# A change to a kernel

A Trainium2 kernel in Tile. Each change is traced through the code before it is run; then its result is given, and at the end why.

## The inputs

From the reference program:

~~~python
D_MODEL = 1024
BATCH = 1
SEQ = 512
DEPTH = 2
BLOCK = 128
HEAD_DIM = 64
N_HEADS_FOX = 16
N_HEADS_DIL = 16
WIDTH_FOX = N_HEADS_FOX * HEAD_DIM
WIDTH_DIL = N_HEADS_DIL * HEAD_DIM
DIL_PATTERNS = ((128, 1), (512, 4), (2048, 16))
N_HEADS_RET = 4
RET_QK_DIM = 256
RET_V_DIM = 512
RET_CHUNK = 128
ROT_BASE = 10000.0
EPS = 1e-6
NEG = -1e30
N_EVEN = (DEPTH + 1) // 2
N_ODD = DEPTH // 2
EVEN_IN = 4 * WIDTH_FOX + N_HEADS_FOX + 4 * WIDTH_DIL
EVEN_MIX = WIDTH_FOX + WIDTH_DIL
ODD_IN = 2 * N_HEADS_RET * RET_QK_DIM + 2 * N_HEADS_RET * RET_V_DIM
ODD_MIX = N_HEADS_RET * RET_V_DIM
kernel_name = "hybrid_fox_dilated_retention_trunk"
f32 = jnp.float32
_drawn_inputs = setup_inputs
def setup_inputs(seed: int = 0) -> dict:
    key = jax.random.key(seed)
    ks = jax.random.split(key, 12)
    x = jax.random.normal(ks[0], (BATCH, SEQ, D_MODEL), f32)
    even_norm = 1.0 + 0.02 * jax.random.normal(ks[1], (N_EVEN, D_MODEL), f32)
    even_w_in = jax.random.normal(ks[2], (N_EVEN, D_MODEL, EVEN_IN), f32) * D_MODEL ** -0.5
    even_b_f = jax.random.uniform(ks[3], (N_EVEN, N_HEADS_FOX), f32, 1.0, 5.0)
    even_w_out = jax.random.normal(ks[4], (N_EVEN, EVEN_MIX, D_MODEL), f32) * EVEN_MIX ** -0.5
    odd_norm = 1.0 + 0.02 * jax.random.normal(ks[5], (N_ODD, D_MODEL), f32)
    odd_w_in = jax.random.normal(ks[6], (N_ODD, D_MODEL, ODD_IN), f32) * D_MODEL ** -0.5
    odd_w_out = jax.random.normal(ks[7], (N_ODD, ODD_MIX, D_MODEL), f32) * ODD_MIX ** -0.5
    final_norm = 1.0 + 0.02 * jax.random.normal(ks[8], (D_MODEL,), f32)
    return {"x": x, "even_norm": even_norm, "even_w_in": even_w_in, "even_b_f": even_b_f,
            "even_w_out": even_w_out, "odd_norm": odd_norm, "odd_w_in": odd_w_in,
            "odd_w_out": odd_w_out, "final_norm": final_norm}
def setup_inputs(seed=0):
    import zlib
    import numpy as np
    out = dict(_drawn_inputs(seed))
    spreads = {}
    factors = {'even_norm': 6.559,
     'final_norm': 8.992,
     'odd_norm': 8.0,
     'odd_w_in': 2.768,
     'odd_w_out': 2.772}
    for name, (base, spread) in spreads.items():
        noise = np.random.default_rng([zlib.crc32(name.encode()), seed]).standard_normal(out[name].shape)
        drawn = base * np.exp(spread * noise) if base else spread * noise
        out[name] = __import__('jax').numpy.asarray(drawn.astype(out[name].dtype))
    for name, factor in factors.items():
        out[name] = (out[name] * factor).astype(out[name].dtype)
    return out
~~~

## The kernel

This version passes the check below. Parts that the changes do not touch are left out, as marked.

~~~python
from contextlib import ExitStack
import numpy as np
import concourse.bass as bass
from concourse import mybir
from concourse._compat import with_exitstack
F32 = mybir.dt.float32
F32R = mybir.dt.float32r
AF = mybir.ActivationFunctionType
ALU = mybir.AluOpType
PSUM = bass.MemoryType.PSUM
P = 128
S = 512
D = 1024
KT = D // P
NT = S // P
EPS = 1e-6
# ... lines 17 to 19 left out
MASKED = 1e30
OFF = (0, 128, 384, 768)
OFFT = (0, 512, 896, 1152)
TRI = 1280
def _tables():
    p = np.arange(P)[:, None]
    g = np.arange(S)[None, :]
    ident = np.eye(P, dtype=np.float32)
    d = p - g + 384
    mult = ((d >= 0) & (d <= 128)).astype(np.int64)
    mult += (d >= 0) & (d % 4 == 0)
    mult += (d >= 0) & (d % 16 == 0)
    dil = np.where(mult > 0, -np.log(np.maximum(mult, 1).astype(np.float64)), MASKED).astype(np.float32)
    causal = np.where(np.arange(P)[None, :] <= p, 0.0, MASKED).astype(np.float32)
    half = 128
    inv = (np.float32(1.0) / (np.float32(10000.0) ** np.linspace(0.0, 1.0, half, dtype=np.float32))).astype(np.float32)
# ... lines 36 to 49 stand in the diff
    keep = ctx.enter_context(tc.tile_pool(name="keep", bufs=1))
    wp = ctx.enter_context(tc.tile_pool(name="wp", bufs=3))
    sm = ctx.enter_context(tc.tile_pool(name="sm", bufs=4))
    pp = ctx.enter_context(tc.tile_pool(name="pp", bufs=3, space=PSUM))
    ps_s = ctx.enter_context(tc.tile_pool(name="ps_s", bufs=2, space=PSUM))
    ps_t = ctx.enter_context(tc.tile_pool(name="ps_t", bufs=2, space=PSUM))
    ps_o = ctx.enter_context(tc.tile_pool(name="ps_o", bufs=1, space=PSUM))
    def r32(ap):
        return ap.bitcast(F32)
    xres = keep.tile([P, NT, D], F32, name="xres")
    xT = keep.tile([P, 2, KT, S], F32R, name="xT")
    xsrc = x[0].rearrange("(t p) d -> p t d", p=P)
    ident = keep.tile([P, P], F32, name="ident")
    dma(out=ident, in_=ident_d)
    dma(out=xres[:, 0, :], in_=xsrc[:, 0, :])
# ... lines 65 to 67 left out
    def norm_gain(g_row, pool_, tag):
        g = pool_.tile([P, D], F32, tag=tag, name="gain")
        dma(out=g, in_=g_row.partition_broadcast(P))
        return g
    def rstd_of(v):
        sd = sm.tile([P, 1], F32, tag="sd", name="sd")
        act.activation(sd, v, AF.Sqrt)
        r = sm.tile([P, 1], F32, tag="rs", name="rs")
        dve.reciprocal(r, sd)
        e = sm.tile([P, 1], F32, tag="re", name="re")
        dve.scalar_tensor_tensor(e, r, v, r, ALU.mult, ALU.mult)
        dve.tensor_scalar(e, e, -0.5, 1.5, ALU.mult, ALU.add)
        dve.tensor_tensor(r, r, e, ALU.mult)
        return r
    def row_scale(t, junk):
# ... lines 83 to 85 left out
        dve.tensor_scalar(v, ss, 1.0 / D, EPS, ALU.mult, ALU.add)
        return rstd_of(v)
    H = D // 2
    def half_stats(st, t, c, junk):
        ss = sm.tile([P, 1], F32, tag="ss", name="ss")
        act.activation(junk, xres[:, t, c * H:(c + 1) * H], AF.Square, accum_out=ss)
        v = sm.tile([P, 1], F32, tag="var", name="var")
        dve.tensor_scalar(v, ss, 1.0 / D, st["v"] if c else EPS, ALU.mult, ALU.add)
        st["v"] = v
        if c:
            st["r"] = rstd_of(v)
    def rms(t, gain, dst):
        dve.scalar_tensor_tensor(dst, xres[:, t, :], row_scale(t, dst), gain, ALU.mult, ALU.mult)
    def split(hi, lo, src, scale=1.0):
        act.activation(hi, src, AF.Copy, scale=scale)
        if scale == 1.0:
            dve.tensor_tensor(lo, src, r32(hi), ALU.subtract)
        else:
            dve.scalar_tensor_tensor(lo, src, scale, r32(hi), ALU.mult, ALU.subtract)
    def transpose_tile(t, xn):
        for q in range(2):
            ps = ps_t.tile([P, 4, P], F32, tag="t", name="ps_xt")
            for k in range(4):
                kt = 4 * q + k
# ... lines 110 to 129 stand in the diff
                l4 = l.rearrange("p k (two f) -> p k two f", two=2)
# ... lines 131 to 152 stand in the diff
                h, l = weights()
                for b in range(2):
                    for k in range(4):
                        kt = kc * 4 + k
                        cs = slice(b * P, (b + 1) * P)
                        three(ps[b], h[:, k, cs], l[:, k, cs], xT[:, 0, kt, :], xT[:, 1, kt, :],
                              kt == 0, kt == KT - 1)
                        if kt == KT - 1:
                            done(b, ps[b])
# ... lines 162 to 168 stand in the diff
            for o in range(NT if by_tile else 2):
                if not by_tile:
                    ws.append(weights())
                for i in range(2 if by_tile else NT):
                    t, kc = (o, i) if by_tile else (i, o)
                    h, l = ws[kc]
                    for k in range(4):
                        kt = kc * 4 + k
                        ts_ = slice(t * P, (t + 1) * P)
                        three(ps[t // 2][:, t % 2, :], xT[:, 0, kt, ts_], xT[:, 1, kt, ts_], h[:, k, :], l[:, k, :],
                              kt == 0 and t % 2 == 0, kt == KT - 1 and t % 2 == 1)
                        if kt == KT - 1 and t % 2 == 1:
                            done(t // 2, ps[t // 2])
                        yield 1.5 * MM
# ... lines 183 to 189 stand in the diff
            for k in range(nk):
                h, l = ws[k // 2]
                yh, yl = y(k // 2)
                ts_ = slice(t * P, (t + 1) * P)
                three(ps, yh[:, k % 2, ts_], yl[:, k % 2, ts_], h[:, k % 2, :], l[:, k % 2, :], k == 0, k == nk - 1)
                if k == nk - 1:
                    xr = xres[:, t, cq * 512:(cq + 1) * 512]
                    dve.tensor_tensor(xr, ps, xr, ALU.add)
                    if by_tile:
                        by_tile(t, cq)
                yield 3 * MM
        def work():
            if by_tile is None:
                for cq in range(2):
                    ws = [weights() for _ in range(nc_)]
                    for t in range(NT):
                        yield from one(t, cq, ws)
            else:
                ws = [[weights() for _ in range(nc_)] for cq in range(2)]
                for t in range(NT):
# ... lines 210 to 215 stand in the diff
        flow = (c for f in fillers for c in f[1])
        for i, step in enumerate(steps):
            step()
            share = upto[i] if upto else (i + 1) / n
            while spent < total * share - 0.3:
                c = next(flow, None)
                if c is None:
                    break
                spent += c
        for _ in flow:
            pass
    win, win1 = even_w_in[0], odd_w_in[0]
# ... lines 228 to 245 stand in the diff
        qp = l0.enter_context(tc.tile_pool(name="qp", bufs=5))
        gp = l0.enter_context(tc.tile_pool(name="gp", bufs=2))
        ap_ = l0.enter_context(tc.tile_pool(name="ap", bufs=4))
        dil = cst.tile([P, S], F32, name="dil")
        causal = cst.tile([P, P], F32, name="causal")
        bf = cst.tile([32, 1], F32, name="bf")
        pool.memset(bf, 0.0)
        def load_constants():
            dma(out=dil, in_=dil_d)
            dma(out=causal, in_=causal_d)
            dma(out=bf[0:16, :], in_=even_b_f.rearrange("o h -> h o"))
        c_th = cst.tile([P, NT, 16], F32, name="c_th")
        c_dram = l0.enter_context(tc.tile_pool(name="cdram", bufs=1, space=bass.MemoryType.DRAM)).tile(
            [16, S], F32, name="c_dram")
        def forget_gates():
            c_hs = ap_.tile([16, S], F32, tag="bias", name="c_hs", bufs=3)
            raw = cst.tile([P, KT, 16], F32, name="fw")
            dma(out=raw, in_=win[:, 4096:4112].rearrange("(k p) c -> p k c", p=P))
            hl = cst.tile([P, KT, 32], F32R, name="fwhl")
            split(hl[:, :, 0:16], hl[:, :, 16:32], raw)
            pf = pp.tile([P, S], F32, tag="p", name="pfa")
            for kt in range(KT):
                pe.matmul(pf[0:32, :], lhsT=hl[:, kt, :], rhs=xT[:, 0, kt, :], start=kt == 0, stop=False)
                pe.matmul(pf[0:16, :], lhsT=hl[:, kt, 0:16], rhs=xT[:, 1, kt, :], start=False, stop=kt == KT - 1)
            z = ap_.tile([32, S], F32, tag="cs", name="fz", bufs=2)
            act.activation(z, pf[0:32, :], AF.Identity, bias=bf, scale=1.0)
            zt = ps_t.tile([P, NT, 32], F32, tag="t", name="ps_zt")
            for t in range(NT):
                pe.transpose(zt[:, t, :], z[:, t * P:(t + 1) * P], ident[0:32, 0:32])
            def tl(n):
                return sm.tile([P, NT * 16], F32, tag="fgate", name=n, bufs=6)
            zz = tl("f_z")
            zz3 = zz.rearrange("p (t h) -> p t h", t=NT)
            dve.tensor_copy(zz3, zt[:, :, 16:32])
            dve.tensor_tensor(zz3, zt[:, :, 0:16], zz3, ALU.add)
            nz = tl("f_nz")
            dve.tensor_scalar(nz, zz, -1.0, None, ALU.mult)
# ... lines 283 to 308 left out
            zero = ap_.tile([16, S], F32, tag="cs", name="zero16", bufs=2)
# ... lines 310 to 316 left out
        def evac_k(store):
            def done(b, ps):
                ka = qp.tile([P, S], F32R, tag="k", name="ka", bufs=6)
                kb = qp.tile([P, S], F32R, tag="k", name="kb", bufs=6)
                kl = qp.tile([P, S], F32R, tag="kl", name="kl", bufs=1)
                split(ka, kl, ps)
                dma(out=r32(kb[64:128, :]), in_=r32(kl[64:128, :]))
                dma(out=r32(kb[0:64, :]), in_=r32(ka[64:128, :]))
                dma(out=r32(ka[64:128, :]), in_=r32(kl[0:64, :]))
                store.extend([ka, kb])
            return done
        def evac_q(store):
            def done(b, ps):
                qa = qp.tile([P, 2, S], F32R, tag="q", name="qa")
                qb = qp.tile([P, 2, S], F32R, tag="q", name="qb")
                split(qa[:, 0, :], qa[:, 1, :], ps, scale=-0.125)
                dma(out=r32(qb[64:128, :, :]), in_=r32(qa[64:128, :, :]))
                dma(out=r32(qb[0:64, 0, :]), in_=r32(qa[64:128, 1, :]))
                dma(out=r32(qb[0:64, 1, :]), in_=r32(qa[64:128, 0, :]))
                dma(out=r32(qa[64:128, 0, :]), in_=r32(qa[0:64, 1, :]))
                dma(out=r32(qa[64:128, 1, :]), in_=r32(qa[0:64, 0, :]))
                store.extend([qa, qb])
            return done
        def evac_v(store):
            def done(b, ps):
                if b == 0:
                    store.append(gp.tile([P, NT, 4, P], F32R, tag="v", name="v"))
                src = ps.rearrange("p t (h d) -> p t h d", d=64)
                vv = store[0][:, 2 * b:2 * b + 2]
                split(vv[:, :, 0::2, 0:64], vv[:, :, 0::2, 64:128], src[:, :, 0::2, :])
                split(vv[:, :, 1::2, 64:128], vv[:, :, 1::2, 0:64], src[:, :, 1::2, :])
            return done
        def evac_gate(store):
            def done(b, ps):
                if b == 0:
                    store.append(gp.tile([P, 2, S], F32, tag="gate", name="gate"))
                dve.tensor_copy(store[0][:, b, :], ps)
                if b == 1:
                    act.activation(store[0], store[0], AF.Silu)
            return done
        def softmax_block(hs, i):
# ... lines 358 to 363 left out
            st = sm.tile([P, 3], F32, tag="st", name="st", bufs=8)
# ... lines 365 to 371 left out
        def transpose_block(hs, j):
# ... lines 373 to 376 left out
            th = ap_.tile([P, n], F32R, tag=f"pth{j}", name="pth", bufs=1)
# ... lines 378 to 380 left out
        def pv_block(hs, j):
# ... lines 382 to 385 left out
            th, tl = hs["pt"][j]
            pe.matmul(po[:, j * P:S], lhsT=v, rhs=th[:, 0:n], start=(j == 0), stop=False)
            pe.matmul(po[:, j * P:S], lhsT=v, rhs=tl[:, 0:n], start=False, stop=(j == NT - 1))
        def finish_head(hs):
            g, (pair, e), po = hs["g"], divmod(hs["hd"], 2), hs["o"]
            if e == 0:
                g["y"] = ap_.tile([P, S], F32, tag="y", name="y", bufs=1)
                g["tmp"] = ap_.tile([P, S], F32, tag="tmp", name="tmp", bufs=1)
# ... lines 394 to 396 left out
            y, tmp = g["y"], g["tmp"]
# ... lines 398 to 401 left out
                pool.tensor_tensor(y, y, g["gate"][0][:, pair, :], ALU.mult)
                split(g["yh"][:, pair, :], g["yl"][:, pair, :], y)
        def fox_bias(head):
            made = {}
            def make(i):
                if "cs" not in made:
                    made["cs"] = ap_.tile([P, S], F32, tag="cs", name="cs", bufs=2)
# ... lines 409 to 411 left out
                pool.tensor_scalar(row[:, 0:n], made["cs"][:, 0:n], 1.0, c_th[:, i, head:head + 1],
                                   ALU.mult, ALU.add)
# ... lines 414 to 419 left out
        for kind in ORDER:
            j = sum(g["kind"] == kind for g in G)
            if kind == "D":
                base, bias, h0, r0 = [4112 + 1024 * i + 256 * j for i in range(4)], dil_bias, 0, 1024 + 256 * j
            else:
                base, bias, h0, r0 = [1024 * i + 256 * j for i in range(4)], fox_bias, 4 * j, 256 * j
            g = dict(kind=kind, q=[], k=[], v=[], gate=[], r0=r0, heads=[])
            cq, ck, cv, cg = base
            g["proj"] = [proj_tokens(win, cv, evac_v(g["v"]), by_tile=not G),
                         proj_features(win, ck, evac_k(g["k"])), proj_features(win, cq, evac_q(g["q"]))]
            g["gproj"] = proj_features(win, cg, evac_gate(g["gate"]))
            for hd in range(4):
                make, get = bias(h0 + hd)
                g["heads"].append(dict(g=g, hd=hd, make=make, bias=get, p={}, pt={}))
            G.append(g)
        heads = [h for g in G for h in g["heads"]]
        def gates():
            forget_gates()
            yield 6.0
        def last_tile(t, c):
            if t == 0 and c == 0:
                late["gain1"] = norm_gain(odd_norm[0], qp, "q")
            if c == 0:
                late["xn"] = qp.tile([P, D], F32, tag="q", name="xn")
            xn = late["xn"]
            half_stats(late, t, c, ap_.tile([P, H], F32, tag="cs", name="junk", bufs=2))
            hs = slice(c * H, (c + 1) * H)
            pool.tensor_tensor(xn[:, hs], xres[:, t, hs], late["gain1"][:, hs], ALU.mult)
            if c:
                for h in range(2):
                    hs = slice(h * H, (h + 1) * H)
                    act.activation(xn[:, hs], xn[:, hs], AF.Copy, scale=late["r"])
                transpose_tile(t, xn)
        def out_of(*js, by_tile=None):
            return out_proj(lambda i: (G[js[i]]["yh"], G[js[i]]["yl"]), even_w_out[0], [G[j]["r0"] for j in js], by_tile)
        outs = {n: out_of(*js) for n, js in OUTS.items()}
        last_out = out_of(7, by_tile=last_tile)
        order = []
        for n in range(8):
            f = []
            if n == ORDER.index("F") - 1:
                f.append(([], gates(), 6.0))
            nxt = G[n + 1]["proj"] if n < 7 else []
            f.append(G[n]["gproj"])
            f += nxt[:1]
            f += [outs[n]] if n in outs else []
# ... lines 466 to 473 stand in the diff
                if ahead < 4 * len(heads):
                    heads[ahead // 4]["make"](3 - ahead % 4)
                if hn < len(heads):
                    hs = heads[hn]
                    hs["q"], hs["k"] = hs["g"]["q"][hs["hd"]], hs["g"]["k"][hs["hd"]]
                    hs["v"] = hs["g"]["v"][0]
                    softmax_block(hs, 3 - k)
                if 0 <= hn - 1 < len(heads):
                    transpose_block(heads[hn - 1], k)
                    if k:
                        pv_block(heads[hn - 1], k - 1)
                if k == 0 and hn >= 2:
                    pv_block(heads[hn - 2], 3)
                    finish_head(heads[hn - 2])
            return go
        warm = pp.tile([P, P], F32, tag="p", name="warm")
        for _ in range(WARM):
# ... lines 491 to 499 stand in the diff
            xn = [qp.tile([P, D], F32, tag="q", name="xn") for _ in range(NT)]
            def begin(t):
                r = row_scale(t, wp.tile([P, D], F32, tag="wl", name="junk"))
                pool.tensor_tensor(xn[t], xres[:, t, :], gain0, ALU.mult)
                return r
            rms(0, gain0, xn[0])
            for t in range(1, NT):
                r = begin(t)
                if t == 1:
                    split_next()
                dve.tensor_scalar(xn[t], xn[t], r, None, ALU.mult)
                transpose_tile(t - 1, xn[t - 1])
                if t == 2:
                    split_next()
            transpose_tile(NT - 1, xn[NT - 1])
        for f in G[0]["proj"]:
            for _ in f[1]:
                pass
        for n in range(8):
            steps = [step(hn, k) for hn in range(4 * n, 4 * n + 4) for k in range(4)]
            if n == 7:
                steps += [step(32, k) for k in range(4)] + [step(33, 0)]
            interleave(steps, order[n])
        for _ in last_out[1]:
# ... lines 524 to 571 stand in the diff
            if j == 0:
                r["a"] = (hp.tile([P, TRI], F32R, tag="ah", name="ah"), hp.tile([P, TRI], F32R, tag="al", name="al"))
            ps = ps_s.tile([P, S], F32, tag="s", name="ps_a")
# ... lines 575 to 583 stand in the diff
            for j in range(i + 1):
                c = OFFT[j] + (i - j) * P
                three(po, ah[:, c:c + P], al[:, c:c + P], vh[:, j, :], vl[:, j, :], j == 0, j == i)
            stt = sm.tile([P, 6], F32, tag="bn", name="bn")
            dve.bn_stats(stt, po)
# ... lines 589 to 598 stand in the diff
                r["y"] = (hp.tile([P, 4, S], F32R, tag="y1h", name="y1h"), hp.tile([P, 4, S], F32R, tag="y1l", name="y1l"))
            pt = ps_t.tile([P, 4, P], F32, tag="t", name="ps_yt")
            for k in range(4):
                pe.transpose(pt[:, k, :], r["yn", i][:, k * P:(k + 1) * P], ident)
# ... lines 603 to 621 stand in the diff
                pool.tensor_tensor(xg, xres[:, t, 0:H], gain[:, 0:H], ALU.mult)
                return
            act.activation(o[:, 0:H], xg, AF.Copy, scale=late["r"])
# ... lines 625 to 640 stand in the diff
            pass
_INS = ['x', 'even_norm', 'even_w_in', 'even_b_f', 'even_w_out', 'odd_norm', 'odd_w_in', 'odd_w_out', 'final_norm']
_OUTS = [((1, 512, 1024), 'float32')]
def kernel(**inputs):
    import numpy as _np
    import concourse.bacc as _bacc
    import concourse.tile as _tile
    from concourse import mybir as _mybir
    from concourse.bass_utils import run_bass_kernel_spmd as _run
    nc = _bacc.Bacc("TRN2", target_bir_lowering=False, num_devices=1)
    arrays, args = {}, []
    named = [(name, _np.ascontiguousarray(inputs[name])) for name in _INS] + list(_tables().items())
    for name, a in named:
        arrays[f"in_{name}_dram"] = a
        args.append(nc.dram_tensor(f"in_{name}_dram", a.shape, _mybir.dt.from_np(a.dtype), kind="ExternalInput").ap())
    for i, (shape, dtype) in enumerate(_OUTS):
        dt = _mybir.dt.from_np(_np.dtype(dtype))
        args.append(nc.dram_tensor(f"out_{i}_dram", shape, dt, kind="ExternalOutput").ap())
# ... lines 659 to 664 left out
~~~

## The check

Each version is built for the chip and then run in the instruction-level simulator with its race detector on. The run must end, and the outputs must be finite and agree with the reference within bounds. A version can fail by a data race, a semaphore race, a deadlock, NaN or inf, wrong values, a read of memory that it has not written, or a refusal by the build. The simulator fills memory that was never written with NaN and refuses most reads of bytes that still belong to an earlier tile. Tile gives a tile its slot at its first write; tiles of one tag take their slots in the order in which the code first writes them, while other ready work may be reordered; a deadlock over slots is found when the kernel is built.

## Change 1, to the kernel above

~~~diff
--- before.py
+++ after.py
@@ -36,14 +36,15 @@
     ang = (np.arange(S, dtype=np.float32)[None, :] * inv[:, None]).astype(np.float32)
     rot = np.stack([np.cos(ang.astype(np.float64)), np.sin(ang.astype(np.float64))], axis=1).astype(np.float32)
     lg = np.log1p(-np.power(np.float32(2.0), np.float32(-5.0) - np.arange(4, dtype=np.float32))).astype(np.float32)
-    rel = (g - p).astype(np.float64)
-    dec = np.where(rel[:, None, :] >= 0,
-                   np.exp(lg.astype(np.float64)[None, :, None] * np.maximum(rel, 0.0)[:, None, :]),
-                   0.0) / 16.0
-    return {"ident": ident, "dil": dil, "causal": causal, "rot": rot, "dec": dec.astype(np.float32)}
+    pos = (np.arange(NT)[None, :] * P + p).astype(np.float64)
+    l64 = lg.astype(np.float64)[None, :, None]
+    ret = np.stack([np.exp(-l64 * pos[:, None, :]) / 16.0, EPS * np.exp(-2.0 * l64 * pos[:, None, :])], axis=1)
+    upper = (np.arange(P)[None, :] >= p).astype(np.float32)
+    return {"ident": ident, "dil": dil, "causal": causal, "rot": rot,
+            "ret": ret.reshape(P, 8 * NT).astype(np.float32), "upper": upper}
 @with_exitstack
 def trunk(ctx: ExitStack, tc, x, even_norm, even_w_in, even_b_f, even_w_out,
-          odd_norm, odd_w_in, odd_w_out, final_norm, ident_d, dil_d, causal_d, rot_d, dec_d, out):
+          odd_norm, odd_w_in, odd_w_out, final_norm, ident_d, dil_d, causal_d, rot_d, ret_d, upper_d, out):
     nc = tc.nc
     pe, act, dve, pool = nc.tensor, nc.scalar, nc.vector, nc.gpsimd
     dma = nc.sync.dma_start
@@ -110,20 +111,46 @@
                 pe.transpose(ps[:, k, :], xn[:, kt * P:(kt + 1) * P], ident)
             dst = xT[:, :, 4 * q:4 * q + 4, t * P:(t + 1) * P]
             split(dst[:, 0], dst[:, 1], ps)
-    plan, loaded, ready, late = [], [], [], {}
-    def load_next():
-        if plan:
-            src, de = plan.pop(0)
-            raw = wp.tile([P, src.shape[0] // P, src.shape[1]], F32, tag="raw", name="w_raw")
-            dma(out=raw, in_=src.rearrange("(k p) c -> p k c", p=P))
-            loaded.append((raw, de))
-    def split_next():
-        if loaded:
-            raw, de = loaded.pop(0)
-            shape = list(raw.shape)
-            wpool = late["wpool"] if de is None else wp
-            h = wpool.tile(shape, F32R, tag="wh", name="w_h")
-            l = wpool.tile(shape, F32R, tag="wl", name="w_l")
+    loads, ready, late = [], [], {}
+    todo = []
+    issued = [0]
+    LOOK = 2
+    def plain_split(raw, shape, de, tiles):
+        h, l = tiles(shape) if tiles else (wp.tile(shape, F32R, tag="wh", name="w_h"),
+                                           wp.tile(shape, F32R, tag="wl", name="w_l"))
+        if de:
+            r = raw.rearrange("p k (f two) -> p k two f", two=2)
+            h4 = h.rearrange("p k (two f) -> p k two f", two=2)
+            l4 = l.rearrange("p k (two f) -> p k two f", two=2)
+            for e in range(2):
+                split(h4[:, :, e], l4[:, :, e], r[:, :, e])
+        else:
+            n = shape[1] // 2
+            for i in range(2):
+                sl = slice(i * n, (i + 1) * n)
+                split(h[:, sl], l[:, sl], raw[:, sl])
+        return h, l
+    def add_chunks(chunks):
+        for c in chunks:
+            if c[0] == "quad":
+                add_quad(*c[1:])
+                continue
+            src, de, tiles = c
+            slot = {}
+            loads.append((src, slot, None))
+            shape = [P, src.shape[0] // P, src.shape[1]]
+            todo.append((len(loads), lambda slot=slot, shape=shape, de=de, tiles=tiles:
+                         plain_split(slot.pop("raw"), shape, de, tiles)))
+    def add_quad(q11, q12, q21, q22, de):
+        sl = [{} for _ in range(4)]
+        base = len(loads)
+        for q, t in ((q11, sl[0]), (q12, sl[1]), (q22, sl[3]), (q21, sl[2])):
+            loads.append((q, t, "quad"))
+        st = {}
+        sub = ALU.subtract
+        def sp(raw):
+            h = wp.tile([P, 4, 256], F32R, tag="wh", name="w_h")
+            l = wp.tile([P, 4, 256], F32R, tag="wl", name="w_l")
             if de:
                 r = raw.rearrange("p k (f two) -> p k two f", two=2)
                 h4 = h.rearrange("p k (two f) -> p k two f", two=2)
@@ -131,22 +158,58 @@
                 for e in range(2):
                     split(h4[:, :, e], l4[:, :, e], r[:, :, e])
             else:
-                n = shape[1] // 2
-                for i in range(2):
-                    sl = slice(i * n, (i + 1) * n)
-                    split(h[:, sl], l[:, sl], raw[:, sl])
-            ready.append((h, l))
-        load_next()
+                split(h, l, raw)
+            return h, l
+        def o_b11():
+            st["t1"] = sl[1]["raw"]
+            st["t3"] = wp.tile([P, 4, 256], F32, tag="raw", name="t3")
+            return sp(sl[0]["raw"])
+        def o_t1():
+            pool.tensor_tensor(st["t3"], sl[3]["raw"], st["t1"], sub)
+            pool.tensor_tensor(st["t1"], st["t1"], sl[0]["raw"], sub)
+            return sp(st["t1"])
+        def o_t2():
+            pool.tensor_tensor(st["t1"], sl[3]["raw"], st["t1"], sub)
+            return sp(st["t1"])
+        def o_t4():
+            pool.tensor_tensor(st["t1"], sl[2]["raw"], st["t1"], sub)
+            return sp(st["t1"])
+        todo.append((base + 1, o_b11))
+        todo.append((base + 3, o_t1))
+        todo.append((base + 3, o_t2))
+        todo.append((base + 3, lambda: sp(sl[3]["raw"])))
+        todo.append((base + 3, lambda: sp(st["t3"])))
+        todo.append((base + 4, lambda: sp(sl[2]["raw"])))
+        todo.append((base + 4, o_t4))
+    at = [0]
+    def load_upto(n):
+        while issued[0] < min(n, len(loads)):
+            src, slot, kind = loads[issued[0]]
+            issued[0] += 1
+            shape = [P, src.shape[0] // P, src.shape[1]]
+            if kind:
+                raw = late["quads"].tile(shape, F32, tag="raw4", name="w_raw")
+            else:
+                raw = wp.tile(shape, F32, tag="raw", name="w_raw")
+            dma(out=raw, in_=src.rearrange("(k p) c -> p k c", p=P))
+            slot["raw"] = raw
+    def split_next():
+        if at[0] < len(todo):
+            need, fn = todo[at[0]]
+            at[0] += 1
+            load_upto(need)
+            ready.append(fn())
+            load_upto(todo[min(at[0] + LOOK - 1, len(todo) - 1)][0])
     def weights():
         split_next()
         return ready.pop(0)
     MM = 0.216
-    def three(ps, ah, al, bh, bl, first, last):
-        pe.matmul(ps, lhsT=ah, rhs=bh, start=first, stop=False)
-        pe.matmul(ps, lhsT=ah, rhs=bl, start=False, stop=False)
-        pe.matmul(ps, lhsT=al, rhs=bh, start=False, stop=last)
+    def three(ps, ah, al, bh, bl, first, last, more=False):
+        pe.matmul(ps, lhsT=ah, rhs=bh, start=first, stop=False, skip_group_check=more)
+        pe.matmul(ps, lhsT=ah, rhs=bl, start=False, stop=False, skip_group_check=more)
+        pe.matmul(ps, lhsT=al, rhs=bh, start=False, stop=last, skip_group_check=more)
     def proj_features(w, c0, done, deinterleave=False):
-        chunks = [(w[kc * 512:(kc + 1) * 512, c0:c0 + 256], deinterleave) for kc in range(2)]
+        chunks = [(w[kc * 512:(kc + 1) * 512, c0:c0 + 256], deinterleave, None) for kc in range(2)]
         def work():
             ps = [pp.tile([P, S], F32, tag="p", name=f"pf{b}") for b in range(2)]
             for kc in range(2):
@@ -162,7 +225,7 @@
                         yield 3 * MM
         return chunks, work(), 48 * MM
     def proj_tokens(w, c0, done, by_tile=False):
-        chunks = [(w[kc * 512:(kc + 1) * 512, c0:c0 + 256], False) for kc in range(2)]
+        chunks = [(w[kc * 512:(kc + 1) * 512, c0:c0 + 256], False, None) for kc in range(2)]
         def work():
             ps = [pp.tile([P, 2, 256], F32, tag="p", name=f"pt{b}") for b in range(2)]
             ws = [weights() for _ in range(2)] if by_tile else []
@@ -183,7 +246,8 @@
         return chunks, work(), 48 * MM
     def out_proj(y, w, rows, by_tile=None):
         nc_, nk = len(rows), 2 * len(rows)
-        chunks = [(w[r:r + 256, cq * 512:(cq + 1) * 512], None if by_tile and nc_ * cq + i > 2 else False)
+        chunks = [(w[r:r + 256, cq * 512:(cq + 1) * 512], False,
+                   (lambda shape: late["own"](shape)) if by_tile and nc_ * cq + i > 2 else None)
                   for cq in range(2) for i, r in enumerate(rows)]
         def one(t, cq, ws):
             ps = pp.tile([P, 512], F32, tag="p", name="po")
@@ -210,6 +274,59 @@
                     for cq in range(2):
                         yield from one(t, cq, ws[cq])
         return chunks, work(), 24 * nk * MM
+    def proj_quad(w, cols, done, features=False, deinterleave=False):
+        q = [[w[kc * 512:(kc + 1) * 512, c:c + 256] for c in cols] for kc in range(2)]
+        chunks = [("quad", q[0][0], q[0][1], q[1][0], q[1][1], deinterleave)]
+        def x_op(name, hl, kt, o):
+            if name == "S3":
+                a, t0 = xT[:, hl, kt, :], 1
+            elif name[0] == "S":
+                a, t0 = late["xS"][:, "124".index(name[1]), hl, kt, :], 0
+                return a if o is None else a[:, o * P:(o + 1) * P]
+            else:
+                a, t0 = xT[:, hl, 4 * (int(name[2]) - 1) + kt, :], int(name[1]) - 1
+            a = a.rearrange("p (t c) -> p t c", c=P)[:, t0::2, :]
+            return a if o is None else a[:, o, :]
+        def product(ps, name, start, stop):
+            h, l = weights()
+            for o in range(2):
+                for kt in range(4):
+                    f, g = start and o == 0 and kt == 0, stop and o == 1 and kt == 3
+                    if features:
+                        os_ = slice(o * P, (o + 1) * P)
+                        dst = ps[:, o, :].rearrange("p (t c) -> p t c", c=P)
+                        if name in ("S1", "S2", "S4"):
+                            dst = ps[:, o, :]
+                        three(dst, h[:, kt, os_], l[:, kt, os_],
+                              x_op(name, 0, kt, None), x_op(name, 1, kt, None), f, g, not start)
+                    else:
+                        three(ps[:, o, :], x_op(name, 0, kt, o), x_op(name, 1, kt, o), h[:, kt, :], l[:, kt, :],
+                              f, g, not start)
+                    yield 1.5 * MM
+        def work():
+            def region(name):
+                return pp.tile([P, 2, 256], F32, tag="p", name=name)
+            def kept(ps, name):
+                c = late["t2k"](name)
+                act.activation(c, ps, AF.Copy)
+                return c
+            X, Y = region("qx"), region("qy")
+            yield from product(X, "A11", True, True)
+            p1 = kept(X, "p1")
+            yield from product(Y, "S1", True, True)
+            p5 = kept(Y, "p5")
+            yield from product(X, "S2", False, True)
+            u2 = kept(X, "u2")
+            yield from product(Y, "S4", False, True)
+            done(0, 1, Y, u2)
+            yield from product(X, "S3", False, True)
+            done(1, 1, X, p5)
+            Z = region("qz")
+            yield from product(Z, "A12", True, True)
+            done(0, 0, Z, p1)
+            yield from product(X, "A22", False, True)
+            done(1, 0, X, None)
+        return chunks, work(), 84 * MM
     def interleave(steps, fillers, upto=None):
         total = sum(f[2] for f in fillers)
         spent, n = 0.0, len(steps)
@@ -228,18 +345,24 @@
     R = []
     for hd in range(4):
         r = dict(hd=hd)
-        qk = [proj_features(win1, c0 + 256 * hd, lambda b, ps, r=r, n=n: late["rotate"](r, n)(b, ps), True)
-              for n, c0 in (("k", 1024), ("q", 0))]
-        v, g = ([proj_tokens(win1, c0 + 512 * hd + 256 * c, lambda b, ps, r=r, n=n, c=c: late[n](r, c)(b, ps),
-                             by_tile=hd == 0 and n == "v" and c == 0)
-                 for c in range(2)] for n, c0 in (("v", 2048), ("g", 4096)))
-        r["proj"] = v + g + qk if hd == 0 else qk + g + v
+        kq = proj_quad(win1, (1024 + 256 * hd, 256 * hd),
+                       lambda th, ch, a, b, r=r: late["rotate"](r, th, ch, a, b), True, True)
+        v0 = 2048 + 512 * hd
+        if hd == 0:
+            v = [proj_tokens(win1, v0 + 256 * c, lambda b, ps, r=r, c=c: late["v"](r, c)(b, ps), by_tile=c == 0)
+                 for c in range(2)]
+        else:
+            v = [proj_quad(win1, (v0, v0 + 256), lambda th, ch, a, b, r=r: late["vq"](r, th, ch, a, b))]
+        g0 = 4096 + 512 * hd
+        r["g"] = proj_quad(win1, (g0, g0 + 256), lambda th, ch, a, b, r=r: late["g"](r, th, ch, a, b))
+        r["proj"] = v + [kq] if hd == 0 else [kq] + v
         r["out"] = out_proj(lambda i, r=r: [z[:, 2 * i:2 * i + 2] for z in r["y"]], odd_w_out[0],
                             [512 * hd, 512 * hd + 256],
                             by_tile=(lambda t, c: late["final"](t, c)) if hd == 3 else None)
         R.append(r)
-    fillers1 = R[0]["proj"] + [f for n in range(4) for f in (([R[n - 1]["out"]] if n else [])
-                                                             + (R[n + 1]["proj"] if n < 3 else []))] + [R[3]["out"]]
+    fill1 = [[R[n]["g"]] + ([R[n - 1]["out"]] if n else [])
+             + (R[n + 1]["proj"] if n < 3 else []) for n in range(4)]
+    fillers1 = R[0]["proj"] + [f for fs in fill1 for f in fs] + [R[3]["out"]]
     plan1 = [c for f in fillers1 for c in f[0]]
     with ExitStack() as l0:
         cst = l0.enter_context(tc.tile_pool(name="cst0", bufs=1))
@@ -466,8 +589,8 @@
             f += nxt[1:]
             order.append(f)
         for f in G[0]["proj"] + [f for fs in order for f in fs] + [last_out]:
-            plan.extend(f[0])
-        plan.extend(plan1)
+            add_chunks(f[0])
+        add_chunks(plan1)
         def step(hn, k):
             def go():
                 ahead = 4 * hn + k + 2
@@ -491,9 +614,9 @@
             pe.matmul(warm, lhsT=ident, rhs=ident, start=True, stop=True)
         gain0 = norm_gain(even_norm[0], qp, "q")
         dma(out=xres[:, 1, :], in_=xsrc[:, 1, :])
-        load_next()
+        load_upto(1)
         dma(out=xres[:, 2, :], in_=xsrc[:, 2, :])
-        load_next()
+        load_upto(2)
         dma(out=xres[:, 3, :], in_=xsrc[:, 3, :])
         load_constants()
         with tc.manual_schedule(engines={mybir.EngineType.Activation, mybir.EngineType.DVE}):
@@ -524,48 +647,100 @@
             pass
     with ExitStack() as l1:
         cst = l1.enter_context(tc.tile_pool(name="cst1", bufs=1))
+        quads = l1.enter_context(tc.tile_pool(name="quads", bufs=4))
         hp = l1.enter_context(tc.tile_pool(name="hp", bufs=1))
-        ap1 = l1.enter_context(tc.tile_pool(name="ap1", bufs=2))
+        ap1 = l1.enter_context(tc.tile_pool(name="ap1", bufs=5))
+        late["quads"] = quads
         rot = cst.tile([P, 2, S], F32, name="rot")
         dma(out=rot, in_=rot_d)
-        cos, sin = rot[:, 0, :], rot[:, 1, :]
-        dec = cst.tile([P, 4, S], F32, name="dec")
-        dma(out=dec, in_=dec_d)
-        def rotate_done(r, which):
-            def done(b, ps):
-                if b == 0:
-                    r["t"] = [ap1.tile([P, S], F32, tag=f"rt{i}", name=f"rt{i}", bufs=1) for i in range(4)]
-                    dve.tensor_tensor(r["t"][0], ps, cos, ALU.mult)
-                    dve.tensor_tensor(r["t"][2], ps, sin, ALU.mult)
-                    return
-                t = r["t"]
-                hi = hp.tile([P, 2, S], F32R, tag=which + "h", name=which + "h")
-                lo = hp.tile([P, 2, S], F32R, tag=which + "l", name=which + "l")
-                dve.tensor_tensor(t[1], ps, sin, ALU.mult)
-                dve.tensor_tensor(t[3], ps, cos, ALU.mult)
-                pool.tensor_tensor(t[0], t[0], t[1], ALU.subtract)
-                pool.tensor_tensor(t[2], t[2], t[3], ALU.add)
-                split(hi[:, 0, :], lo[:, 0, :], t[0])
-                split(hi[:, 1, :], lo[:, 1, :], t[2])
-                r[which] = hi, lo
-            return done
+        ret = cst.tile([P, 2, 4, NT], F32, name="ret")
+        dma(out=ret, in_=ret_d.rearrange("p (a h t) -> p a h t", a=2, h=4))
+        upper = cst.tile([P, P], F32, name="upper")
+        dma(out=upper, in_=upper_d)
+        xS = cst.tile([P, 3, 2, 4, 256], F32R, name="xS")
+        late["xS"] = xS
+        def t2k(name):
+            return ap1.tile([P, 2, 256], F32, tag="t", name=name)
+        late["t2k"] = t2k
+        def x_sums():
+            def quarter(hl, kc, th):
+                a = xT[:, hl, 4 * kc:4 * kc + 4, :]
+                return a.rearrange("p k (t c) -> p k t c", c=P)[:, :, th::2, :]
+            def whole(kc, th, i, eng):
+                f = tmp[kc][th][i]
+                eng.tensor_tensor(f, r32(quarter(0, kc, th)[:, :, i, :]), r32(quarter(1, kc, th)[:, :, i, :]), ALU.add)
+                return f
+            big = [hp.tile([P, 4, 4, P], F32, tag=f"y1{n}", name="xf") for n in "hl"]
+            tmp = [[[big[i][:, 2 * kc + th] for i in range(2)] for th in range(2)] for kc in range(2)]
+            sub = ALU.subtract
+            for i in range(2):
+                a21, a22 = whole(0, 1, i, dve), whole(1, 1, i, pool)
+                a11, a12 = whole(0, 0, i, pool), whole(1, 0, i, pool)
+                cs = slice(i * P, (i + 1) * P)
+                dve.tensor_tensor(a22, a21, a22, ALU.add)
+                split(xS[:, 0, 0, :, cs], xS[:, 0, 1, :, cs], a22)
+                dve.tensor_tensor(a22, a22, a11, sub)
+                split(xS[:, 1, 0, :, cs], xS[:, 1, 1, :, cs], a22)
+                dve.tensor_tensor(a12, a12, a22, sub)
+                split(xS[:, 2, 0, :, cs], xS[:, 2, 1, :, cs], a12)
+                pool.tensor_tensor(a21, a11, a21, sub)
+                late["s3", i] = a21
+        def x_s3():
+            for i in range(2):
+                a = xT.rearrange("p a k (t c) -> p a k t c", c=P)[:, :, 0:4, 2 * i + 1, :]
+                split(a[:, 0], a[:, 1], late["s3", i])
+        def rotate_done(r, th, ch, a, b):
+            which = "kq"[ch]
+            if which not in r:
+                r[which] = (hp.tile([P, 2, S], F32R, tag=which + "h", name=which + "h"),
+                            hp.tile([P, 2, S], F32R, tag=which + "l", name=which + "l"))
+            if b is None:
+                src, tc_ = a, t2k("rc")
+            else:
+                src = tc_ = b
+                dve.tensor_tensor(b, a, b, ALU.add)
+            ts_ = t2k("rs")
+            def table(n):
+                t = rot[:, n, :].rearrange("p (t c) -> p t c", c=P)[:, th::2, :]
+                return t.unsqueeze(1).to_broadcast([P, 2, 2, P])
+            c4, tc4, ts4 = (z.rearrange("p e (t c) -> p e t c", c=P) for z in (src, tc_, ts_))
+            dve.tensor_tensor(ts4, c4, table(1), ALU.mult)
+            dve.tensor_tensor(tc4, c4, table(0), ALU.mult)
+            pool.tensor_tensor(tc_[:, 0], tc_[:, 0], ts_[:, 1], ALU.subtract)
+            pool.tensor_tensor(tc_[:, 1], ts_[:, 0], tc_[:, 1], ALU.add)
+            hi, lo = (z.rearrange("p e (t c) -> p e t c", c=P)[:, :, th::2, :] for z in r[which])
+            split(hi, lo, tc4)
+        def v_tiles(r):
+            if "v" not in r:
+                r["v"] = (hp.tile([P, NT, S], F32R, tag="vh", name="vh"),
+                          hp.tile([P, NT, S], F32R, tag="vl", name="vl"))
+            return r["v"]
         def v_done(r, c):
             def done(b, ps):
-                if b == 0 and c == 0:
-                    r["v"] = (hp.tile([P, NT, S], F32R, tag="vh", name="vh"),
-                              hp.tile([P, NT, S], F32R, tag="vl", name="vl"))
                 cs = slice(256 * c, 256 * (c + 1))
-                split(r["v"][0][:, 2 * b:2 * b + 2, cs], r["v"][1][:, 2 * b:2 * b + 2, cs], ps)
+                vh, vl = v_tiles(r)
+                split(vh[:, 2 * b:2 * b + 2, cs], vl[:, 2 * b:2 * b + 2, cs], ps)
             return done
-        def g_done(r, c):
-            def done(b, ps):
-                if b == 0 and c == 0:
-                    r["g"] = hp.tile([P, NT, S], F32, tag="gate1", name="gate1", bufs=2)
-                cs = slice(256 * c, 256 * (c + 1))
-                dve.tensor_copy(r["g"][:, 2 * b:2 * b + 2, cs], ps)
-                if b == 1 and c == 1:
-                    act.activation(r["g"], r["g"], AF.Silu)
-            return done
+        def vq_done(r, th, ch, a, b):
+            vh, vl = v_tiles(r)
+            c = a
+            if b is not None:
+                c = b
+                dve.tensor_tensor(b, a, b, ALU.add)
+            cs = slice(256 * ch, 256 * (ch + 1))
+            split(vh[:, th::2, cs], vl[:, th::2, cs], c)
+        def g_done(r, th, ch, a, b):
+            if "gate" not in r:
+                r["gate"], r["gn"] = hp.tile([P, NT, S], F32, tag="gate1", name="gate1"), 0
+            g = r["gate"]
+            gq = g[:, th::2, 256 * ch:256 * (ch + 1)]
+            if b is None:
+                act.activation(gq, a, AF.Copy)
+            else:
+                dve.tensor_tensor(gq, a, b, ALU.add)
+            r["gn"] += 1
+            if r["gn"] == 4:
+                act.activation(g, g, AF.Silu)
         def scores(r, j):
             n = S - P * j
             (kh, kl), (qh, ql) = r["k"], r["q"]
@@ -575,9 +750,10 @@
             for e in range(2):
                 three(ps[:, 0:n], kh[:, e, j * P:(j + 1) * P], kl[:, e, j * P:(j + 1) * P],
                       qh[:, e, j * P:S], ql[:, e, j * P:S], e == 0, e == 1)
-            a = ap1.tile([P, S], F32, tag="a", name="a")
-            dve.tensor_tensor(a[:, 0:n], ps[:, 0:n], dec[:, r["hd"], 0:n], ALU.mult)
-            split(r["a"][0][:, OFFT[j]:OFFT[j] + n], r["a"][1][:, OFFT[j]:OFFT[j] + n], a[:, 0:n])
+            hi, lo = (z[:, OFFT[j]:OFFT[j] + n] for z in r["a"])
+            split(hi, lo, ps[:, 0:n], scale=ret[:, 0, r["hd"], j:j + 1])
+            for z in (hi, lo):
+                pool.tensor_tensor(z[:, 0:P], r32(z[:, 0:P]), upper, ALU.mult)
         def retain(r, i):
             (ah, al), (vh, vl) = r["a"], r["v"]
             po = ps_o.tile([P, S], F32, tag="o", name="ps_r")
@@ -589,10 +765,10 @@
             mv = sm.tile([P, 2], F32, tag="mv", name="mv")
             dve.bn_aggr(mv, stt)
             v = sm.tile([P, 1], F32, tag="var", name="var1")
-            dve.tensor_scalar(v, mv[:, 1:2], EPS, None, ALU.add)
-            yn = ap1.tile([P, S], F32, tag="yn", name="yn")
+            dve.tensor_tensor(v, mv[:, 1:2], ret[:, 1, r["hd"], i:i + 1], ALU.add)
+            yn = t2k("yn").rearrange("p a b -> p (a b)")
             dve.tensor_scalar(yn, po, mv[:, 0:1], rstd_of(v), ALU.subtract, ALU.mult)
-            pool.tensor_tensor(yn, yn, r["g"][:, i, :], ALU.mult)
+            pool.tensor_tensor(yn, yn, r["gate"][:, i, :], ALU.mult)
             r["yn", i] = yn
         def y_block(r, i):
             if i == 0:
@@ -603,19 +779,29 @@
             split(r["y"][0][:, :, i * P:(i + 1) * P], r["y"][1][:, :, i * P:(i + 1) * P], pt)
         def steps_of(r, f):
             return [lambda fn=fn, i=i: fn(r, i) for fn, i in f]
-        UPTO = (.06, .12, .18, .24, .30, .36, .42, .48, .55, .62, .68, .74)
+        def upto(n, rest, last):
+            g = fill1[n][0][2] / sum(f[2] for f in fill1[n])
+            return [g * (i + 1) / NT + 0.02 for i in range(NT)] + [
+                g + 0.02 + (last - g - 0.02) * (i + 1) / rest for i in range(rest)]
         SCORES = [(scores, j) for j in range(NT)]
         REST = [(retain, 0), (retain, 1), (y_block, 0), (retain, 2), (y_block, 1), (retain, 3), (y_block, 2), (y_block, 3)]
-        late.update(wpool=l1.enter_context(tc.tile_pool(name="wlast", bufs=1)), rotate=rotate_done, v=v_done, g=g_done)
-        for f in R[0]["proj"]:
-            for _ in f[1]:
-                pass
+        late.update(own=lambda shape: (hp.tile(shape, F32R, tag="qh", name="w_h"), hp.tile(shape, F32R, tag="ql", name="w_l")),
+                    rotate=rotate_done, v=v_done, vq=vq_done, g=g_done)
+        (first, second, kq0) = R[0]["proj"]
+        for _ in first[1]:
+            pass
+        x_sums()
+        for _ in second[1]:
+            pass
+        x_s3()
+        for _ in kq0[1]:
+            pass
         dst = out[0].rearrange("(t p) d -> p t d", p=P)
         def final(t, c):
             gain = late["gain"]
             if c == 0:
                 late["o"] = wp.tile([P, D], F32, tag="raw", name="o")
-                late["xg"] = ap1.tile([P, H], F32, tag="a", name="xg")
+                late["xg"] = t2k("xg").rearrange("p a b -> p (a b)")
             o, xg = late["o"], late["xg"]
             half_stats(late, t, c, o[:, c * H:(c + 1) * H])
             if c == 0:
@@ -625,16 +811,17 @@
             dve.scalar_tensor_tensor(o[:, H:D], xres[:, t, H:D], late["r"], gain[:, H:D], ALU.mult, ALU.mult)
             for h in range(2):
                 dma(out=dst[:, t, h * H:(h + 1) * H], in_=o[:, h * H:(h + 1) * H])
-        late["gain"] = norm_gain(final_norm, hp, "gain")
         late["final"] = final
         for n in range(3):
-            fill = ([R[n - 1]["out"]] if n else []) + R[n + 1]["proj"]
-            interleave(steps_of(R[n], SCORES + REST), fill, UPTO)
+            interleave(steps_of(R[n], SCORES + REST), fill1[n], upto(n, len(REST), .75))
         tiles = R[3]["out"][1]
         def out_tile(r, t):
             for _ in range(8):
                 next(tiles)
-        interleave(steps_of(R[3], SCORES + [(retain, i) for i in range(NT)]), [R[2]["out"]])
+        def gain_in(r, i):
+            late["gain"] = norm_gain(final_norm, hp, "kh")
+        interleave(steps_of(R[3], SCORES + [(gain_in, 0)] + [(retain, i) for i in range(NT)]), fill1[3],
+                   upto(3, 1 + NT, 1.0))
         for fn in steps_of(R[3], [(y_block, 0), (y_block, 1), (out_tile, 0), (y_block, 2), (out_tile, 1), (y_block, 3)]):
             fn()
         for _ in tiles:
~~~

### Trace

1. The hunks in order.
 - `_tables`: `dec` goes; `ret` [128, 32] and `upper` [128, 128] come.
 - Weight stream: `plan`/`loaded` become `loads`, `todo`, `issued`, `at`. Tag `raw4` (pool `quads`, 4 slots) is new, and `t3` goes in tag `raw`.
 - `three`: gains `skip_group_check`.
 - `out_proj`: its last chunk goes to `late["own"]` (tags `qh`/`ql`).
 - `proj_quad`: seven products in PSUM regions X, Y, Z of tag `p`.
 - Layer 1: k/q, v (heads 1 to 3) and g use quads. `xS`, `x_sums`, `x_s3` and tag `t` (5 slots) are new.
 - `scores`/`retain`: new scaling and epsilon.
 - Schedule: `fill1` and `upto`; the final gain goes to tag `kh`.

2. Table. `pos` is [128,4] and `l64` [1,4,1], so each half is [128,4,4]; the stack on axis 1 is [128,2,4,4] = 32 columns, matching `"p (a h t)"`. The old factor was exp(l(i-j))/16. The new one keeps exp(-l·j)/16 on the key partition and drops exp(l·i). That scales row i by exp(-l·i), so its variance scales by exp(-2l·i), and epsilon carries the same factor. At l = -0.0317 and i = 511 the factor is about 1e7, its square 1e14: finite. `upper` keeps column c >= p, the causal half of the diagonal block.

3. Is the algebra of the quad right? `todo` gives B11, T1, T2, B22, T3, B21, T4.
 - `o_t1`: t3 = B22-B12, then t1 = B12-B11. `o_t2`: t1 = B22-T1. `o_t4`: t1 = B21-T2.
 - X = A11·B11 is kept as p1; Y = S1·T1 as p5; X += S2·T2 gives u2.
 - Y += S4·B22, and Y+u2 = C12. X += S3·T3, and X+p5 = C22. Z = A12·B21, and Z+p1 = C11. X += A22(B21-T2) gives C21.
 These are the Winograd identities, and each `done(th, ch, ...)` names the right quarter.

4. Does `x_sums` supply the matching S? `whole(0,1)` is kc 0, odd tiles = A21; `whole(1,1)` A22; `whole(0,0)` A11; `whole(1,0)` A12. The in-place chain gives A21+A22, minus A11, then A12 minus that, then A11-A21. `x_s3` puts the last over the A21 bytes. The only later readers there are the "S3" products; both plain v projections, which need A21, are traced earlier, and `x_op` never asks for "A21". `big` is [4,4,128] fp32 = 8 KiB, the size of `y1h`.

5. `o_b11` reads `sl[1]["raw"]` but needs only `base + 1`. Can the key be missing? The previous `split_next` ends with `load_upto(todo[at+1][0])`, here `base + 3`, so q11, q12 and q22 are loaded. A quad is never first in `todo`.

6. Could `late["quads"]` be wanted during layer 0? Two early `split_next` calls keep splits two ahead of use, and loads two beyond those. When the last layer-0 chunk L-1 is taken, L+1 is split and L+3 loaded. L to L+3 are the four plain v chunks and the quad starts at L+4, so the first quad load falls in layer 1, after the assignment.

7. Slots of `raw4`. The next quad's q11 loads after `B21` was split; the old q11's last read was in `o_t1`. q12' and q22' load after `o_t4`. `t3` lives from entry 1 to entry 4, while no `raw` load is issued. While a quad runs, tag `wh` holds the current pair plus two ahead, 3 slots. At the end, chunk N-1 uses `own`; its first write comes at the first `out_tile`, after all readers of head 3's `q`.

8. PSUM bits. A region is 2×256 fp32 = one bank. `start` occurs only at o=0, kt=0, clearing the whole bank; o=1 then overwrites where bits are clear, as the Trainium skill's PSUM page states. Later products have no start and find all 512 bits set, so they add. `kept` and `done` read X or Y between products, and nothing but PE writes them. Tile's bank tracker orders these reads against the next PE writes. Banks: 3+2+2+1 = 8.

9. Rotation. With b given, `ts4` (sine) is written before `tc4` overwrites b. Then tc[0] = even·cos - odd·sin and tc[1] = even·sin + odd·cos. With b None the source is PSUM and the outputs are new tiles. Each pattern has three free dimensions, and at most one tensor input is PSUM. Pool touches only SBUF.

10. Could tag `t` deadlock? Worst case: p1, p5, u2, yn_a and yn_b hold five slots and `rs` waits. yn_a is freed by `y_block`'s transposes, which need only a `ps_t` slot. For n=1, `y_block` 0 is traced at share 0.383, while the previous head's `out` runs to 180/348 = 0.517; its evacuation must await those matmuls. They need `pp`, `wh` and `raw`, which wait on tag `t` only for tiles earlier in that tag's order, such as those of the g quad before them. The chain ends.

11. Is `r["gate"]` complete at `retain` 0? After step 3 the target is the g share plus 0.02 of the total, less 0.3. For n=3 the total is 180·0.216 = 38.9, so the margin is 0.78-0.3 = 0.48 > 0; the generator is resumed past its last yield and Silu is issued. n=0 gives 0.79. Lengths: 4+8 = 12 and 4+5 = 9, equal to the steps. `vh` of the next head is first written after `retain` 3 in both n=0 (0.667 against 0.651) and n=1 (0.759).

12. `split(..., scale=ret[...])`: the slice is [128,1], legal for ACT and as a DVE pointer scalar; `scale == 1.0` should be false for it. The masked in-place Pool multiply writes both halves before `retain` reads them.

13. Space in layer 1, bytes per partition.
 - `keep`: 16384+32768+512 = 49664. `wp`: 36864. `sm`, visible tags padded to 32: about 2688.
 - `cst1`: 4096+128+512+24576 = 29312. `quads`: 16384.
 - `hp`: 16384+16384+8192+10240+16384 = 67584. `ap1`: 10240.
 - Sum 212736, against about 208 KiB = 212992. It barely fits on the printed lines. Tags in left-out lines and the exact limit are not visible, so this stays open.

14. Weighing. Algebra, bits, slot order and gate timing close. The riskiest new access is the overwrite of A21 in `xT`, closed by the placing of `x_s3()` after `second[1]` and by `x_op` reading that place only as "S3". The remaining risk is a build refusal for space. The forecast is a pass, with H as the alternative.

Verdict before the run: it passes the check (chance of passing: 73 in 100).

### Result

The version passed the check.

## Why change 1 passed

A near version read memory that it had not written, or went out of bounds:

~~~text
RuntimeError: Attempt to read data for sbuf tensor gate1_7510 (id: 1150) accessed memory that's potentially conflicting with
  - pi_6283 (line 488, id: 998)
  - pi_6368 (line 488, id: 1010)
~~~

From that version to this one:

~~~diff
--- before.py
+++ after.py
@@ -780,5 +780,8 @@
         def steps_of(r, f):
             return [lambda fn=fn, i=i: fn(r, i) for fn, i in f]
-        UPTO = (.06, .12, .18, .24, .30, .36, .42, .48, .55, .62, .68, .74)
+        def upto(n, rest, last):
+            g = fill1[n][0][2] / sum(f[2] for f in fill1[n])
+            return [g * (i + 1) / NT + 0.02 for i in range(NT)] + [
+                g + 0.02 + (last - g - 0.02) * (i + 1) / rest for i in range(rest)]
         SCORES = [(scores, j) for j in range(NT)]
         REST = [(retain, 0), (retain, 1), (y_block, 0), (retain, 2), (y_block, 1), (retain, 3), (y_block, 2), (y_block, 3)]
@@ -811,5 +814,5 @@
         late["final"] = final
         for n in range(3):
-            interleave(steps_of(R[n], SCORES + REST), fill1[n], UPTO)
+            interleave(steps_of(R[n], SCORES + REST), fill1[n], upto(n, len(REST), .75))
         tiles = R[3]["out"][1]
         def out_tile(r, t):
@@ -818,5 +821,6 @@
         def gain_in(r, i):
             late["gain"] = norm_gain(final_norm, hp, "kh")
-        interleave(steps_of(R[3], SCORES + [(gain_in, 0)] + [(retain, i) for i in range(NT)]), fill1[3])
+        interleave(steps_of(R[3], SCORES + [(gain_in, 0)] + [(retain, i) for i in range(NT)]), fill1[3],
+                   upto(3, 1 + NT, 1.0))
         for fn in steps_of(R[3], [(y_block, 0), (y_block, 1), (out_tile, 0), (y_block, 2), (out_tile, 1), (y_block, 3)]):
             fn()
~~~

The easiest place to break is `retain`, which reads `r["gate"][:, i, :]`. The change puts a head's gate projection into the same `interleave` that consumes it. Before, `g` belonged to `r["proj"]` and was finished one head earlier.

For n=0 the gate is 84 of 252 units, share 0.333. The near version kept `UPTO`, and `retain` 0, the fifth step, is traced once the fillers have reached about 0.24. `done(0, 1, ...)` runs at 48/252 = 0.190, so the key exists, but `done(0, 0, Z, p1)` runs at 72/252 = 0.286. Columns 0 to 255 of token tile 0 then have no earlier write. The read meets bytes of older tiles, which fits the message naming `gate1_7510` against `pi_6283` and `pi_6368`. That head 0 is the reader is likely; the message does not say so.

`upto` puts the fourth target at g + 0.02. For n=0 that is 0.353·54.43 - 0.3 = 18.93, above the gate's 18.14, so the generator resumes past its last yield and Silu is traced. For n=3 the margin is 0.48. The deciding rule, that a tile must be written in code before it is read, comes from the code and the message.

On a chip. No chip run of this version is shown, and a pass in the simulator leaves that open.

The trace in hindsight. Step 11 decided it: it asked whether the gate is complete at `retain` 0, and its margins 0.79 and 0.48 recount correctly. Its aside on `vh` is false: "first written after `retain` 3 in both n=0 (0.667 against 0.651)". 0.667 is where the v projection starts; the first `vq_done` comes at 216/252 = 0.857 (n=1: 312/348 = 0.897, not 0.759). The order it claims still holds. The sum of 212736 bytes in step 13 rested on left-out lines; the accepted build settles that doubt, and the slot deadlock asked about in step 10. Step 14 named the A21 overwrite in `xT` as the riskiest access; the near run shows the gate's timing was at least as fragile.

To carry over. When a producer moves into the same interleaved stream as its consumer, recompute the share reached before the first consuming step, including the generator's resume past its last yield, for every head's filler list.
